# A change to a kernel

A Trainium2 kernel in raw Bass. Each change is traced through the code before it is run; then its result is given, and at the end why.

## The inputs

From the reference program:

~~~python
D_MODEL = 1024
BATCH = 1
SEQ = 256
DEPTH = 4
HEAD_DIM = 128
N_HEADS = D_MODEL // HEAD_DIM
N_DIFF_HEADS = D_MODEL // (2 * HEAD_DIM)
D_FF = 2816
ROPE_THETA = 500000.0
ROT_DIM = HEAD_DIM // 4
Q_BLOCK = 128
N_MIXERS = 3
EPS = 1e-6
NEG = -1e30
SB_NEG = -1e4
N_SB = (DEPTH + 2) // 3
N_DIFF = (DEPTH + 1) // 3
N_FOX = DEPTH // 3
kernel_name = "hybrid_sb_diff_fox_macaron"
F32 = jnp.float32
_drawn_inputs = setup_inputs
def setup_inputs(seed: int = 0) -> dict:
    key = jax.random.key(seed)
    ks = jax.random.split(key, 13)
    D, F = D_MODEL, D_FF
    x = jax.random.normal(ks[0], (BATCH, SEQ, D), F32)
    norm_g = 1.0 + 0.02 * jax.random.normal(ks[1], (DEPTH, 3, D), F32)
    final_g = 1.0 + 0.02 * jax.random.normal(ks[2], (D,), F32)
    ffn_w_gate = jax.random.normal(ks[3], (DEPTH, 2, D, F), F32) * D ** -0.5
    ffn_w_up = jax.random.normal(ks[4], (DEPTH, 2, D, F), F32) * D ** -0.5
    ffn_w_down = jax.random.normal(ks[5], (DEPTH, 2, F, D), F32) * F ** -0.5
    w_qkv = jax.random.normal(ks[6], (DEPTH, D, 3 * D), F32) * D ** -0.5
    w_o = jax.random.normal(ks[7], (DEPTH, D, D), F32) * D ** -0.5
    diff_lambda = 0.1 * jax.random.normal(ks[8], (N_DIFF, 4, HEAD_DIM), F32)
    diff_subln_g = 1.0 + 0.02 * jax.random.normal(ks[9], (N_DIFF, 2 * HEAD_DIM), F32)
    fox_w_f = jax.random.normal(ks[10], (N_FOX, D, N_HEADS), F32) * 0.5 * D ** -0.5
    fox_b_f = 2.0 + 0.1 * jax.random.normal(ks[11], (N_FOX, N_HEADS), F32)
    return {"x": x, "norm_g": norm_g, "final_g": final_g,
            "ffn_w_gate": ffn_w_gate, "ffn_w_up": ffn_w_up, "ffn_w_down": ffn_w_down,
            "w_qkv": w_qkv, "w_o": w_o,
            "diff_lambda": diff_lambda, "diff_subln_g": diff_subln_g,
            "fox_w_f": fox_w_f, "fox_b_f": fox_b_f}
def setup_inputs(seed=0):
    import zlib
    import numpy as np
    out = dict(_drawn_inputs(seed))
    spreads = {}
    factors = {'final_g': 7.805, 'diff_subln_g': 14.876, 'fox_b_f': 31.064, 'fox_w_f': 8.0}
    for name, (base, spread) in spreads.items():
        noise = np.random.default_rng([zlib.crc32(name.encode()), seed]).standard_normal(out[name].shape)
        drawn = base * np.exp(spread * noise) if base else spread * noise
        out[name] = __import__('jax').numpy.asarray(drawn.astype(out[name].dtype))
    for name, factor in factors.items():
        out[name] = (out[name] * factor).astype(out[name].dtype)
    return out
~~~

## The kernel

This version passes the check below. Parts that the changes do not touch are left out, as marked.

~~~python
import math
from contextlib import ExitStack
import numpy as np
import concourse.bass as bass
from concourse import mybir
F32 = mybir.dt.float32
F32R = mybir.dt.float32r
ALU = mybir.AluOpType
ACT = mybir.ActivationFunctionType
AX_X = mybir.AxisListType.X
P = 128
D, T, FF, DEPTH = 1024, 256, 2816, 4
HD = 128
DT = D // P
TB = T // P
COLS = 256
CHUNK = DT * COLS
HALF = CHUNK // 2
# ... lines 19 to 22 left out
CHUNKS = DEPTH * (2 * FFN_CHUNKS + ATT_CHUNKS)
NORMS = 3 * DEPTH + 1
V_BANK = 2, 3, 2, 0
APART = 1, 2, 0, 3
BANKS = 4
# ... lines 28 to 33 stand in the diff
SCALE = HD ** -0.5
EPS = 1e-6
NEG = -1e30
TRI = T + P
# ... lines 38 to 48 stand in the diff
FFN_ORDER = ([("top", 0), ("bottom", 0)]
             + [x for u in range(1, UNITS) for x in (("top", u), ("bottom", u), ("down", u - 1))]
             + [("down", UNITS - 1)])
def constants():
    c = np.zeros((P, C_END), np.float32)
    a = np.arange(P)
# ... lines 55 to 59 left out
    strict = np.where(a[:, None] < a[None, :], 0.0, NEG)
    causal = np.where(a[None, :] <= a[:, None], 0.0, NEG)
    for at, mask in ((C_STRICT_T, strict), (C_CAUSAL, causal)):
        c[:, at:at + P] = mask
        c[:, at + 2 * P:at + 3 * P] = mask
# ... lines 65 to 76 stand in the diff
    for layer in range(DEPTH):
        for part in range(3):
            att = part == 1
            out.append((layer, 3 * layer + part, chunk, att, layer if att else ffn))
# ... lines 81 to 83 left out
def trunk(nc, stream, x_in, gains, consts, lam_in, subln_in, wf_in, bf_in, final_in, out):
    with ExitStack() as ctx:
        def sb(name, shape, dt=F32):
            return ctx.enter_context(nc.sbuf_tensor(name, shape, dt))
        def sem(name):
            return ctx.enter_context(nc.semaphore(name))
        raw = sb("raw", [P, RAW, CHUNK])
# ... lines 91 to 99 left out
        q_t = sb("q_t", [P, 2, T])
        k_t = sb("k_t", [P, 2, T])
        w_t = sb("w_t", [P, 2, TRI])
        cst = sb("cst", [P, C_END])
# ... lines 104 to 121 left out
        lam_e = sb("lam_e", [P, 2])
        lam = sb("lam", [P, 2])
# ... lines 124 to 129 stand in the diff
        acc = ctx.enter_context(nc.psum_tensor("acc", [P, 4, 512], F32))
        work = ctx.enter_context(nc.psum_tensor("work", [P, 4, 512], F32))
        raw_loaded = [sem(f"raw_loaded{i}") for i in range(RAW)]
        ident_loaded, const_loaded, gain_loaded = sem("ident_loaded"), sem("const_loaded"), sem("gain_loaded")
# ... lines 134 to 142 left out
        mean_ready, r_col_ready = sem("mean_ready"), sem("r_col_ready")
# ... lines 144 to 146 left out
        h_hi_ready, h_split = sem("h_hi_ready"), sem("h_split")
        down_used = sem("down_used")
# ... lines 149 to 155 stand in the diff
        mix_in = sem("mix_in")
        mixed_psum = sem("mixed_psum")
        logw_ready = sem("logw_ready")
        w_ready = sem("w_ready")
        pv_psum = sem("pv_psum")
        raw_half_loaded, hi_half_ready, lo_half_ready = sem("raw_half_loaded"), sem("hi_half_ready"), sem("lo_half_ready")
        osq_ready, ovar_psum, ovar_ready, or_ready, on_ready = (
# ... lines 163 to 168 stand in the diff
        const_ready, idle_ready = sem("const_ready"), sem("idle_ready")
        dve_step, act_step = sem("dve_step"), sem("act_step")
        acc_early, x_early, r_apart_ready = sem("acc_early"), sem("x_early"), sem("r_apart_ready")
        y_ready, stored = sem("y_ready"), sem("stored")
        last_gained_ready, last_ready = sem("last_gained_ready"), sem("last_ready")
        ones = cst[:, C_ONES:C_ONES + P]
        ident = cst[:, C_IDENT:C_IDENT + P]
        later = cst[:, C_LATER:C_LATER + P]
        cum = cst[:, C_CUM:C_CUM + 2 * P]
        strict_t = cst[:, C_STRICT_T:C_STRICT_T + TRI]
# ... lines 179 to 185 stand in the diff
        attn = work[:, 2:4, 0:TRI]
        last_gained = wide_flat[:, 0:HALF_D]
# ... lines 188 to 192 left out
        both = lambda a: a.unsqueeze(1).broadcast_to([a.shape[0], 2, a.shape[1]])
        flat = lambda a: a.rearrange("p a b -> p (a b)")
        halves = lambda ap: ap.rearrange("p (h t) -> p h t", h=2)
# ... lines 196 to 201 left out
        def turned(bank):
# ... lines 203 to 220 left out
        def slot_free(eng, c, turn=0):
# ... lines 222 to 224 left out
            layer, n, c0, att, no = [p for p in phases() if p[2] <= c][-1]
# ... lines 226 to 234 left out
            elif what == "v":
                eng.wait_ge(v_psum, layer * PAIRS + j // 2 * 2 + 2)
            elif what == "o":
                eng.wait_ge(out_used, layer * (PAIRS - 1) + j + 1)
            else:
                eng.wait_ge(qk_psum, 2 * (layer * PAIRS + j) + (what == "k") + 1)
        block = ctx.enter_context(nc.Block())
        @block.sync
# ... lines 243 to 256 stand in the diff
                sp.wait_ge(lo_ready, c - RAW + 1)
                load(c, c)
            for tile, source in ((cst[:, 0:C_IDENT], consts[:, 0:C_IDENT]), (cst[:, C_LATER:], consts[:, C_LATER:]), (lam_q[:], lam_in), (subln[:], subln_in),
                                 (wf[:], wf_in), (bf[:], bf_in), (final_gain[:], final_in)):
                sp.dma_start(tile, source).then_inc(const_loaded, 16)
            rounds = CHUNKS // RAW - PEELED
            with sp.Fori(0, rounds) as turn:
                for k in range(RAW):
                    sp.wait_ge(lo_ready, turn * RAW + ((PEELED - 1) * RAW + k + 1))
                    load(RAW + k, turn * RAW + (PEELED * RAW + k))
            for c in range((rounds + PEELED) * RAW, CHUNKS):
                sp.wait_ge(lo_ready, c - RAW + 1)
                load(c, c)
            for i, bank in enumerate(banks_of(NORMS - 1)):
                cols = slice(bank // TB * HALF_D, (bank // TB + 1) * HALF_D)
                if i == BANKS - 1:
                    sp.wait_ge(last_ready, 1)
                    sp.dma_start(out[:, bank % TB, cols], last_gained).then_inc(stored, 16)
                else:
                    sp.wait_ge(y_ready, i + 1)
                    sp.dma_start(out[:, bank % TB, cols], x_part(bank)).then_inc(stored, 16)
            sp.wait_ge(stored, 16 * BANKS)
        @block.gpsimd
        def _(pool):
# ... lines 281 to 283 left out
            for n in range(NORMS - 1):
                pool.wait_ge(mean_ready, n + 1)
                nc.gpsimd.tensor_tensor(r_col[:, 0:1], mean[:, 0:1], half_neg[:, 0:1], ALU.pow)
                nc.gpsimd.tensor_tensor(r_col[:, 1:2], mean[:, 1:2], half_neg[:, 1:2], ALU.pow).then_inc(r_col_ready, 1)
                if n == 3 * KINDS.index(DIFF) + 1:
                    pool.wait_ge(ovar_ready, PAIRS)
                    nc.gpsimd.tensor_tensor(r_apart[:, 0:1], mean_apart[:, 0:1], half_neg[:, 0:1], ALU.pow)
                    nc.gpsimd.tensor_tensor(r_apart[:, 1:2], mean_apart[:, 1:2], half_neg[:, 1:2],
                                            ALU.pow).then_inc(r_apart_ready, 1)
            for tb in range(TB):
                pool.wait_ge(mean_ready, NORMS + tb)
                nc.gpsimd.tensor_tensor(r_col[:, tb:tb + 1], mean[:, tb:tb + 1], half_neg[:, tb:tb + 1],
                                        ALU.pow).then_inc(r_col_ready, 1)
        @block.scalar
        def _(act):
# ... lines 299 to 303 left out
            def hi(c, turn=0):
                act.wait_ge(raw_loaded[c % RAW], 16 * (c // RAW + 1) + turn * (16 * RING // RAW))
                slot_free(act, c, turn)
                nc.scalar.activation(w_hi[:, c % RING, :], raw[:, c % RAW, :], ACT.Copy).then_inc(hi_ready, 1)
            def first_hi(half):
                if half == 0:
                    act.wait_ge(raw_half_loaded, 16)
                    nc.scalar.activation(w_hi[:, 0, 0:HALF], raw[:, 0, 0:HALF], ACT.Copy).then_inc(hi_half_ready, 1)
                else:
                    act.wait_ge(raw_loaded[0], 16)
                    nc.scalar.activation(w_hi[:, 0, HALF:], raw[:, 0, HALF:], ACT.Copy).then_inc(hi_ready, 1)
                    split[0] = 1
            def split_to(c):
                while split[0] <= min(c, CHUNKS - 1):
                    hi(split[0])
                    split[0] += 1
            def ffn(layer, n, c0, _, f):
                split_to(c0 + (4 if n else 3))
                def hidden_hi(u, turn):
                    act.wait_ge(h_psum, u + 1 + turn * 2)
                    nc.scalar.activation(m_hi[:, u % 2 * 2:u % 2 * 2 + 2, :], halves(unit_bank(u, 0)),
                                         ACT.Copy).then_inc(h_hi_ready, 1)
                def step(s, c, turn):
# ... lines 327 to 336 left out
                    if s == 0:
                        act.wait_ge(r_col_ready, n + 1)
# ... lines 339 to 351 left out
            def attention(layer, n, c0, _, kind):
                first = layer * PAIRS
                kind = KINDS[layer]
                def values(j):
                    split_to(c0 + ATT_ORDER.index(("v", j)) + 3)
                    act.wait_ge(v_psum, first + j + 1)
                    if j == 0:
                        act.wait_ge(r_col_ready, n + 1)
                    half, tb = j // TB, j % TB
                    nc.scalar.activation(v[:, tb, half * HALF_D:(half + 1) * HALF_D], work[:, V_BANK[j], :],
                                         ACT.Identity, scale=r_col[:, tb:tb + 1]).then_inc(v_ready, 1)
                act.preload_act_table_set("natural_log_exp_and_others")
                values(0)
                values(1)
# ... lines 366 to 371 stand in the diff
                    own_step()
                    nc.scalar.activation(fg[:, 1], fg[:, 1], ACT.Exp, scale=-1.0).then_inc(act_step, 1)
# ... lines 374 to 377 left out
                def weights(b):
                    if kind == STICK:
                        act.wait_ge(logw_ready, KINDS[:layer].count(STICK) * PAIRS + b - first + 1)
                        nc.scalar.activation(w_t[:], s_b, ACT.Exp).then_inc(w_ready, 1)
                    else:
                        maps = 1 if kind == DIFF else 2
                        act.wait_ge(mixed_psum, b + 1)
                        nc.scalar.activation(w_t[:, 0:maps], attn[:, 0:maps], ACT.Copy).then_inc(w_ready, 1)
                def mix(b):
                    act.wait_ge(pv_psum, b + 1)
                    slot = 2 * (b % 2)
                    if kind != DIFF:
                        nc.scalar.activation(m_hi[:, slot:slot + 2, :], halves(work[:, 0, :]),
                                             ACT.Copy).then_inc(mix_hi_ready, 1)
                        return
                    if b == first + PAIRS - 1:
# ... lines 394 to 398 left out
                        nc.scalar.activation(scratch[:, 2, 0:2 * T], work[:, 0, :], ACT.Square).then_inc(osq_ready, 1)
                        return
                    nc.scalar.activation(head_out, work[:, 0, :], ACT.Copy)
                    nc.scalar.activation(scratch[:, 2, 0:2 * T], work[:, 0, :], ACT.Square).then_inc(osq_ready, 1)
# ... lines 403 to 454 left out
            def gained_hi(n, bank):
                act.wait_ge(turned_ready, BANKS * n + bank + 1)
                nc.scalar.activation(xg_part(xg_hi, bank), turned_gained(bank), ACT.Copy).then_inc(xg_hi_ready, 1)
            def next_input(n):
# ... lines 459 to 477 left out
                else:
                    for i in range(BANKS):
                        square_sum(n, i)
                    act.wait_ge(last_gained_ready, 1)
# ... lines 482 to 487 stand in the diff
            for phase in phases():
                (attention if phase[3] else ffn)(*phase)
                next_input(phase[1] + 1)
        @block.vector
        def _(dve):
            split = [0]
            own = [0]
            def done(ins):
                own[0] += 1
                ins.then_inc(dve_step, 1)
                dve.wait_ge(dve_step, own[0])
            def lo(c, turn=0):
                dve.wait_ge(hi_ready, c + 1 + turn * RING)
                nc.vector.tensor_tensor(w_lo[:, c % RING, :], raw[:, c % RAW, :], w_hi[:, c % RING, :].bitcast(F32),
                                        ALU.subtract).then_inc(lo_ready, 1)
            def first_lo(half):
                if half == 0:
                    dve.wait_ge(hi_half_ready, 1)
                    nc.vector.tensor_tensor(w_lo[:, 0, 0:HALF], raw[:, 0, 0:HALF], w_hi[:, 0, 0:HALF].bitcast(F32),
                                            ALU.subtract).then_inc(lo_half_ready, 1)
                else:
                    dve.wait_ge(hi_ready, 1)
                    nc.vector.tensor_tensor(w_lo[:, 0, HALF:], raw[:, 0, HALF:], w_hi[:, 0, HALF:].bitcast(F32),
                                            ALU.subtract).then_inc(lo_ready, 1)
                    split[0] = 1
            def split_to(c):
                while split[0] <= min(c, CHUNKS - 1):
                    lo(split[0])
                    split[0] += 1
# ... lines 517 to 520 left out
            def norm_diag(n):
                dve.wait_ge(r_col_ready, n + 1)
                for tb in range(TB):
                    ins = nc.vector.tensor_scalar(r_diag[:, tb * P:(tb + 1) * P], ident, r_col[:, tb:tb + 1], None,
                                                  ALU.mult)
                ins.then_inc(r_diag_ready, 1)
            def norm_row(n):
                dve.wait_ge(r_row_psum, n // 3 + 1)
                nc.vector.tensor_copy(r_row[:], acc[:, 1, 0:T]).then_inc(r_row_ready, 1)
# ... lines 530 to 536 stand in the diff
                                            m_hi[:, u % 2 * 2:u % 2 * 2 + 2, :].bitcast(F32),
                                            ALU.subtract).then_inc(h_split, 1)
                def step(s, c, turn):
# ... lines 540 to 549 left out
                    if s == 0:
                        dve.wait_ge(r_col_ready, n + 1)
                    for tb in range(TB):
                        dve.wait_ge(silu_ready, u * TB + tb + 1 + turn * 4)
# ... lines 554 to 559 stand in the diff
                        body(turn)
                    split[0] = c0 + 3 * (UNITS - 2) - 1 + RING
                hidden_lo(f * UNITS + UNITS - 1, 0)
                split_to(c0 + FFN_CHUNKS + 1)
            def attention(layer, n, c0, _, kind):
                kind = KINDS[layer]
                first = layer * PAIRS
                if layer == 0:
                    dve.wait_ge(const_loaded, 16 * 7)
                split_to(c0 + 2)
                norm_mean(n)
                norm_diag(n)
                split_to(c0 + 3)
                norm_row(n)
                split_to(c0 + 4)
# ... lines 575 to 580 stand in the diff
                    done(nc.vector.tensor_tensor(lam[:, 0:1], lam_e[:, 0:1], lam_e[:, 1:2], ALU.subtract))
                    done(nc.vector.tensor_scalar(lam[:, 1:2], lam[:, 0:1], LAM_INIT, None, ALU.add))
                if kind == FOX:
# ... lines 584 to 590 left out
                    nc.vector.scalar_tensor_tensor(out=flat(fg[:, 3]), in0=flat(fg[:, 0]), scalar=0.0,
                                                   in1=flat(fg[:, 2]), op0=ALU.min,
                                                   op1=ALU.subtract).then_inc(logf_ready, 1)
# ... lines 594 to 602 left out
                def forget_bias():
                    for pair in range(PAIRS):
                        dve.wait_ge(bias_psum, pair + 1)
                        for h in range(2):
                            bank = work[:, 1 if pair % 2 else 3, h * T:(h + 1) * T]
                            head = 2 * pair + h
                            nc.vector.tensor_tensor(wide[:, head, 0:P], causal[:, 0:P], bank[:, 0:P], ALU.subtract)
                            ins = nc.vector.tensor_tensor(wide[:, head, P:TRI], causal[:, P:TRI], bank, ALU.subtract)
                        ins.then_inc(bias_ready, 1)
                    dve.wait_ge(bias_ready, PAIRS)
                def scale_qk(dst, bank, count, scale):
                    dve.wait_ge(qk_psum, count)
# ... lines 615 to 625 stand in the diff
                    nc.vector.tensor_tensor(s_b, s_a, attn, ALU.subtract).then_inc(logw_ready, 1)
                def mix(b):
                    slot = 2 * (b % 2)
                    dve.wait_ge(mix_hi_ready, b + 1)
                    nc.vector.tensor_tensor(m_lo[:, slot:slot + 2, :], halves(work[:, 0, :]),
                                            m_hi[:, slot:slot + 2, :].bitcast(F32),
                                            ALU.subtract).then_inc(mix_ready, 1)
# ... lines 633 to 636 left out
                def sub_norm(b):
                    dve.wait_ge(or_ready, b - first + 1)
                    nc.vector.tensor_tensor(halves(head_out), halves(head_out), both(scratch[:, 2, 0:T]),
                                            ALU.mult).then_inc(on_ready, 1)
# ... lines 641 to 662 left out
                def early_update(i):
                    if i < BANKS - 1:
                        dve.wait_ge(acc_early, i + 1)
                    else:
                        dve.wait_ge(out_used, (layer + 1) * (PAIRS - 1))
                    nc.vector.tensor_tensor(x_part(i), acc[:, i, :], x_part(i), ALU.add).then_inc(x_early, 1)
                def mask(a):
                    j = a - first
                    dve.wait_ge(scores_psum, a + 1)
                    if kind == STICK:
                        nc.vector.tensor_tensor(s_a, attn, both(strict_t), ALU.add).then_inc(scores_ready, 1)
# ... lines 674 to 686 left out
                    nc.vector.tensor_scalar(neg_max[:], row_max[:], -1.0, None, ALU.mult).then_inc(scores_ready, 1)
# ... lines 688 to 710 left out
                for j in range(PAIRS + 1):
                    a, b = first + j, first + j - 1
                    if j < PAIRS:
                        q_chunk = c0 + ATT_ORDER.index(("q", j))
                        if kind != DIFF or j == 0:
                            split_to(q_chunk + 3)
                        if not (kind == DIFF and j == 2):
                            scale_qk(q_t, 0, 2 * a + 1, SCALE)
                        split_to(q_chunk + 3)
# ... lines 720 to 726 stand in the diff
                            split_to(q_chunk + 4)
                    if kind == STICK and j in (2, 4):
                        log_weights(b)
                    if j < PAIRS:
                        scale_qk(k_t, 1, 2 * a + 2, 1.0)
# ... lines 732 to 738 stand in the diff
                        mix(b)
                    if j == PAIRS and kind == DIFF:
                        early_update(0)
                        early_update(1)
                        apart_split(b)
# ... lines 744 to 749 stand in the diff
                            split_to(q_chunk + (5 if j == 1 else 4))
                        sub_norm(b)
                        if j == 2:
                            split_to(q_chunk + 5)
# ... lines 754 to 766 left out
            def update(n, i, scale):
                bank = banks_of(n)[i]
                dve.wait_ge(acc_ready, BANKS * (n - 1) + i + 1)
                if n == 3 * KINDS.index(DIFF) + 2:
                    dve.wait_ge(r_apart_ready, 1)
                    dve.wait_ge(x_early, i + 1)
                    nc.vector.scalar_tensor_tensor(out=x_part(bank), in0=work[:, APART[i], :],
                                                   scalar=r_apart[:, bank % TB:bank % TB + 1], in1=x_part(bank),
                                                   op0=ALU.mult, op1=ALU.add).then_inc(x_updated, 1)
                    return
                nc.vector.scalar_tensor_tensor(out=x_part(bank), in0=acc[:, bank, :], scalar=scale, in1=x_part(bank),
                                               op0=ALU.mult, op1=ALU.add).then_inc(x_updated, 1)
            def gained(n, bank):
                by_row = gain[:, n, bank // TB * FIRST_KS:(bank // TB + 1) * FIRST_KS]
                dve.wait_ge(turned_psum, BANKS * n + bank + 1)
                nc.vector.tensor_tensor(turned_gained(bank), turned(bank),
                                        by_row.unsqueeze(2).broadcast_to([P, FIRST_KS, P]),
                                        ALU.mult).then_inc(turned_ready, 1)
            def gained_lo(n, bank):
                dve.wait_ge(xg_hi_ready, BANKS * n + bank + 1)
                nc.vector.tensor_tensor(xg_part(xg_lo, bank), turned_gained(bank), xg_part(xg_hi, bank).bitcast(F32),
                                        ALU.subtract).then_inc(xg_ready, 1)
# ... lines 789 to 829 left out
            def final_output(tb, half):
                dve.wait_ge(r_col_ready, NORMS + tb)
                part = x_part(TB * half + tb)
                nc.vector.scalar_tensor_tensor(out=part, in0=part, scalar=r_col[:, tb:tb + 1],
                                               in1=final_gain[:, half * HALF_D:(half + 1) * HALF_D],
                                               op0=ALU.mult, op1=ALU.mult).then_inc(y_ready, 1)
            def final_gained():
                dve.wait_ge(x_updated, BANKS * (NORMS - 1))
                nc.vector.tensor_tensor(last_gained, x_part(3), final_gain[:, HALF_D:], ALU.mult).then_inc(last_gained_ready, 1)
# ... lines 839 to 844 left out
        def _(pe):
            def product(dst, a_hi, a_lo, b_hi, b_lo, start, stop, skip=False):
# ... lines 847 to 856 stand in the diff
            def contract_bank(c, slot, bank, first, last, dst=None):
                dst = acc[:, bank, :] if dst is None else dst
                tokens = slice(bank % TB * P, (bank % TB + 1) * P)
                cols = slice(bank // TB * HALF_D, (bank // TB + 1) * HALF_D)
                for t in range(2):
                    ins = product(dst, m_hi[:, slot + t, tokens], m_lo[:, slot + t, tokens],
# ... lines 863 to 882 left out
            def norm_row(n):
                pe.wait_ge(r_diag_ready, n // 3 + 1)
                nc.tensor.matmul(acc[:, 1, 0:T], ones, r_diag[:], start=True, stop=True).then_inc(r_row_psum, 1)
            def ffn(layer, n, c0, _, f):
                def gate_up(u, tb, c, ks):
                    tokens = slice(tb * P, (tb + 1) * P)
# ... lines 889 to 898 left out
                def gate_up_rest(u, tb, c, ks):
                    tokens = slice(tb * P, (tb + 1) * P)
# ... lines 901 to 906 left out
                def very_first_step(u):
# ... lines 908 to 910 left out
                    pe.wait_ge(ident_loaded, 16)
# ... lines 912 to 992 left out
            def attention(layer, n, c0, _, kind):
                kind = KINDS[layer]
                first = layer * PAIRS
                if layer == 0:
                    pe.wait_ge(const_loaded, 16 * 7)
                def values(js):
                    half = js[0] // 2
                    for part in range(2):
                        c = c0 + ATT_ORDER.index(("v", 2 * half + part))
                        pe.wait_ge(lo_ready, c + 1)
                        for j in js:
                            tokens = slice(j % TB * P, (j % TB + 1) * P)
                            if half == 0:
                                pe.wait_ge(xg_ready, BANKS * n + TB * part + j + 1)
                            for k in range(part * FIRST_KS, (part + 1) * FIRST_KS):
                                ins = product(work[:, V_BANK[j], :], xg_hi[:, k, tokens], xg_lo[:, k, tokens],
                                              wide_chunk(w_hi, c)[:, k % FIRST_KS, :],
                                              wide_chunk(w_lo, c)[:, k % FIRST_KS, :], start=k == 0, stop=k == DT - 1)
                            if part:
                                ins.then_inc(v_psum, 1)
                            elif j == 0:
                                turn_part(n, 3)
                def lambda_sums():
# ... lines 1016 to 1037 stand in the diff
                    nc.tensor.matmul(work[:, 3, 8:16], ones, fg[:, 3, 0, :], start=True, stop=False)
                    nc.tensor.matmul(work[:, 3, 8:16], cum[:, 0:P], fg[:, 3, 1, :], start=False,
                                     stop=True).then_inc(cum_psum, 1)
                def forget_bias(pairs):
                    pe.wait_ge(lf_wide_ready, 1)
                    for pair in pairs:
                        if pair == 1:
                            pe.wait_ge(qk_ready, 2 * first + 2)
# ... lines 1046 to 1053 left out
                def scores(a):
                    pe.wait_ge(qk_ready, 2 * a + 2)
# ... lines 1056 to 1066 left out
                def mixed(b):
                    pe.wait_ge(mix_in, b + 1)
                    for h in range(1 if kind == DIFF else 2):
                        bank = work[:, 2 + h, :]
                        if kind == STICK:
                            nc.tensor.matmul(bank[:, 0:TRI], later, s_c[:, h, :], start=True, stop=True)
                            ins = nc.tensor.matmul(bank[:, P:T], ones, s_c[:, h, T:TRI], start=False, stop=True,
                                                   skip_group_check=True)
                        else:
                            for at in range(0, TRI, P):
                                ins = nc.tensor.transpose(bank[:, at:at + P], s_a[:, h, at:at + P], ident)
                    ins.then_inc(mixed_psum, 1)
                def weighted_values(b):
                    pe.wait_ge(w_ready, b + 1)
                    for h in range(2):
                        bank, cols = work[:, 0, h * T:(h + 1) * T], slice((2 * (b - first) + h) * HD, (2 * (b - first) + h + 1) * HD)
                        w = w_t[:, 0 if kind == DIFF else h, :]
                        nc.tensor.matmul(bank, v[:, 0, cols], w[:, 0:T], start=True, stop=True)
                        ins = nc.tensor.matmul(bank[:, P:T], v[:, 1, cols], w[:, T:TRI], start=False, stop=True,
                                               skip_group_check=True)
                    ins.then_inc(pv_psum, 1)
                def output_squares(j):
                    pe.wait_ge(osq_ready, j)
                    nc.tensor.matmul(work[:, 3, 0:T], ones, scratch[:, 2, 0:T], start=True, stop=False)
                    nc.tensor.matmul(work[:, 3, 0:T], ones, scratch[:, 2, T:2 * T], start=False,
                                     stop=True).then_inc(ovar_psum, 1)
                def output(j, banks=(0, 1, 2, 3)):
                    c, b = c0 + ATT_ORDER.index(("o", j)), first + j
                    if banks[0] == 0:
                        pe.wait_ge(lo_ready, c + 1)
                        pe.wait_ge(mix_ready, b + 1)
                    if j == PAIRS - 1:
                        contract_last(c, 2 * (b % 2), n + 1)
                        return
                    if kind == DIFF and j == PAIRS - 2:
                        for bank in banks:
                            ins = contract_bank(c, 2 * (b % 2), bank, False, True)
                            ins.then_inc(acc_early if bank < BANKS - 1 else out_used, 1)
                        return
                    ins = contract_pair(c, 2 * (b % 2), j == 0, banks)
                    if banks[-1] == 3:
                        ins.then_inc(out_used, 1)
                def apart_squares():
                    pe.wait_ge(osq_ready, PAIRS)
                    for tb in range(TB):
                        for h in range(2):
                            at = h * T + tb * P
# ... lines 1114 to 1116 left out
                def output_apart():
# ... lines 1118 to 1121 left out
                    for i in range(BANKS):
                        if i == BANKS - 1:
                            pe.wait_ge(ovar_ready, PAIRS)
                        contract_bank(c, 2 * (b % 2), i, True, True, work[:, APART[i], :]).then_inc(acc_ready, 1)
# ... lines 1126 to 1129 left out
                for j in range(PAIRS):
# ... lines 1131 to 1134 left out
                    if j >= 2:
                        pe.wait_ge(osq_ready, j - 1) if kind == DIFF else pe.wait_ge(mix_ready, b)
# ... lines 1137 to 1143 left out
                    head_projection(c, 0, 1)
                    if kind == FOX and j == 1:
                        pe.wait_ge(bias_ready, PAIRS)
                    head_projection(c + 1, 1, 0)
                    if j == 0 and kind == FOX:
# ... lines 1149 to 1163 stand in the diff
                        values((3,))
                        if kind == FOX:
                            forget_bias((2, 3))
                            pe.wait_ge(bias_ready, 3)
                        if layer == 0:
                            pe.wait_ge(lam_exp, 1)
# ... lines 1170 to 1187 stand in the diff
                before, between = ((), (0, 1)) if kind == STICK else ((0, 1), (2,)) if kind == DIFF else ((0,), (1,))
                if before:
                    output(PAIRS - 2, before)
                mixed(last)
                output(PAIRS - 2, between)
# ... lines 1193 to 1201 left out
def kernel(x, norm_g, final_g, ffn_w_gate, ffn_w_up, ffn_w_down, w_qkv, w_o,
# ... lines 1203 to 1207 left out
    stream = np.empty((CHUNKS, P, CHUNK), np.float32)
# ... lines 1209 to 1211 left out
    half = lambda i: slice(i * HALF_D, (i + 1) * HALF_D)
    quarter = lambda w, i: wide_rows(w[half(i % 2), half(i // 2)])
    both = lambda a, b, i, u: wide_rows(np.concatenate([w[half(i), u * COLS:(u + 1) * COLS] for w in (a, b)], 1))
    chunks = []
    for layer in range(DEPTH):
        for part in range(3):
# ... lines 1218 to 1227 left out
        stream[c] = chunk
# ... lines 1229 to 1237 left out
        "wf": tiles(np.asarray(fox_w_f)[0]),
# ... lines 1239 to 1247 left out
~~~

## The check

Each version is built for the chip and then run in the instruction-level simulator with its race detector on. The run must end, and the outputs must be finite and agree with the reference within bounds. A version can fail by a data race, a semaphore race, a deadlock, NaN or inf, wrong values, a read of memory that it has not written, or a refusal by the build. The simulator fills memory that was never written with NaN and refuses most reads of bytes that still belong to an earlier tile.

## Change 1, to the kernel above

~~~diff
--- before.py
+++ after.py
@@ -28,6 +28,7 @@
 HALF_D = D // 2
 FIRST_KS = DT // 2
 PEELED = 4
+CONSTS = 7
 IDLE_TURNS = 8
 RAW = 3
 RING = 6
@@ -38,11 +39,12 @@
 ROWS = slice(0, P), slice(P, TRI)
 STICK, DIFF, FOX = range(3)
 KINDS = [i % 3 for i in range(DEPTH)]
+LAM_INIT = 0.8 - 0.6 * math.exp(-0.3 * KINDS.index(DIFF))
 ROT = 32
-LAM_INIT = 0.8 - 0.6 * math.exp(-0.3 * KINDS.index(DIFF))
 C_ONES, C_IDENT, C_LATER, C_CUM = 0, 128, 256, 384
-C_STRICT_T, C_CAUSAL, C_COS, C_SIN, C_ROT = 640, 1024, 1408, 1664, 1920
-C_END = 1952
+C_STRICT_T, C_CAUSAL, C_COS, C_SIN = 640, 1024, 1408, 1664
+C_END = 1920
+HALVES_SWAPPED = [(i + ROT // 2) % ROT for i in range(ROT)]
 ATT_ORDER = ([("v", 0), ("v", 1), ("q", 0), ("k", 0), ("v", 2), ("v", 3), ("q", 1), ("k", 1)]
              + [x for j in range(2, PAIRS) for x in (("q", j), ("k", j), ("o", j - 2))]
              + [("o", PAIRS - 2), ("o", PAIRS - 1)])
@@ -65,12 +67,9 @@
     half = ROT // 2
     inv = np.float32(500000.0) ** (-np.arange(half, dtype=np.float32) * np.float32(2.0) / np.float32(ROT))
     ang = (np.arange(T, dtype=np.float32)[:, None] * inv[None, :].astype(np.float32)).astype(np.float64).T
-    for at, f in ((C_COS, np.cos), (C_SIN, np.sin)):
-        c[0:half, at:at + T] = f(ang)
+    for at, f, sign in ((C_COS, np.cos, 1.0), (C_SIN, np.sin, -1.0)):
+        c[0:half, at:at + T] = sign * f(ang)
         c[half:ROT, at:at + T] = f(ang)
-    for m in range(half):
-        c[m + half, C_ROT + m] = -1.0
-        c[m, C_ROT + m + half] = 1.0
     return c
 def phases():
     out, chunk, ffn = [], 0, 0
@@ -124,6 +123,8 @@
         subln = sb("subln", [P, 2])
         subln_s = sb("subln_s", [P, 2])
         wf = sb("wf", [P, DT, 8])
+        wf_hi = sb("wf_hi", [P, DT, 8], F32R)
+        wf_lo = sb("wf_lo", [P, DT, 8], F32R)
         bf = sb("bf", [P, 8])
         fg = sb("fg", [P, 4, TB, 8])
         cum_col = sb("cum_col", [P, TB, 8])
@@ -149,7 +150,7 @@
         out_used = sem("out_used")
         v_psum, v_ready = sem("v_psum"), sem("v_ready")
         qk_psum, qk_ready = sem("qk_psum"), sem("qk_ready")
-        rope_in, rope_psum = sem("rope_in"), sem("rope_psum")
+        rope_in = sem("rope_in")
         scores_psum = sem("scores_psum")
         scores_ready = sem("scores_ready")
         exp_ready = sem("exp_ready")
@@ -163,6 +164,7 @@
             sem("osq_ready"), sem("ovar_psum"), sem("ovar_ready"), sem("or_ready"), sem("on_ready"))
         mix_hi_ready, mix_ready = sem("mix_hi_ready"), sem("mix_ready")
         lam_in_ready, lam_psum, lam_exp, lam_ready = sem("lam_prod"), sem("lam_psum"), sem("lam_exp"), sem("lam_ready")
+        wf_hi_ready, wf_ready = sem("wf_hi_ready"), sem("wf_ready")
         f_psum, f_ready, f_ln, logf_ready = sem("f_psum"), sem("f_ready"), sem("f_ln"), sem("logf_ready")
         cum_psum, lf_wide_ready, bias_psum, bias_ready = (
             sem("cum_psum"), sem("lf_wide_ready"), sem("bias_psum"), sem("bias_ready"))
@@ -179,7 +181,6 @@
         causal = cst[:, C_CAUSAL:C_CAUSAL + TRI]
         cos = cst[0:ROT, C_COS:C_COS + T]
         sin = cst[0:ROT, C_SIN:C_SIN + T]
-        rot = cst[0:ROT, C_ROT:C_ROT + ROT]
         xg_hi, xg_lo = xg[:, 0], xg[:, 1]
         wide_flat = wide[:].rearrange("p a b -> p (a b)")
         squares = [wide_flat[:, (BANKS + i) * HALF_D:(BANKS + i + 1) * HALF_D] for i in range(2)]
@@ -243,14 +244,11 @@
         def _(sp):
             def load(c, chunk):
                 sp.dma_start(raw[:, c % RAW, :], stream[chunk]).then_inc(raw_loaded[c % RAW], 16)
-            sp.dma_start(cst[:, C_IDENT:C_LATER], consts[:, C_IDENT:C_LATER]).then_inc(ident_loaded, 16)
             for half in range(2):
                 cols = slice(half * HALF_D, (half + 1) * HALF_D)
                 sp.dma_start(x[:, :, cols], x_in[:, :, cols]).then_inc(x_loaded[half], 16)
                 if half == 0:
                     sp.dma_start(gain[:], gains).then_inc(gain_loaded, 16)
-                part = slice(half * HALF, (half + 1) * HALF)
-                sp.dma_start(raw[:, 0, part], stream[0, :, part]).then_inc(raw_loaded[0] if half else raw_half_loaded, 16)
             for c in range(1, RAW):
                 load(c, c)
             for c in range(RAW, PEELED * RAW):
@@ -366,6 +364,9 @@
                 if layer == 0:
                     act.wait_ge(lam_psum, 1)
                     nc.scalar.activation(lam_e[:], work[:, 3, 0:2], ACT.Exp).then_inc(lam_exp, 1)
+                if layer == 0:
+                    act.wait_ge(const_loaded, 16 * CONSTS)
+                    nc.scalar.activation(wf_hi[:], wf[:], ACT.Copy).then_inc(wf_hi_ready, 1)
                 if kind == FOX:
                     act.wait_ge(f_ready, 1)
                     nc.scalar.activation(fg[:, 1], fg[:, 0], ACT.Abs).then_inc(act_step, 1)
@@ -482,6 +483,10 @@
                     act.wait_ge(r_col_ready, NORMS + 1)
                     nc.scalar.activation(last_gained, last_gained, ACT.Identity,
                                          scale=r_col[:, 1:2]).then_inc(last_ready, 1)
+            act.dma_start(cst[:, C_IDENT:C_LATER], consts[:, C_IDENT:C_LATER]).then_inc(ident_loaded, 16)
+            for half in range(2):
+                part = slice(half * HALF, (half + 1) * HALF)
+                act.dma_start(raw[:, 0, part], stream[0, :, part]).then_inc(raw_loaded[0] if half else raw_half_loaded, 16)
             act.wait_ge(const_ready, 1)
             nc.scalar.activation(warm[:], half_neg[:, 0:1], ACT.Silu)
             next_input(0)
@@ -530,7 +535,9 @@
             def ffn(layer, n, c0, _, f):
                 split_to(c0 + 2)
                 norm_mean(n)
-                split_to(c0 + 4)
+                if n == 0:
+                    dve.wait_ge(r_col_ready, 1)
+                split_to(c0 + (4 if n else 3))
                 def hidden_lo(u, turn):
                     dve.wait_ge(h_hi_ready, u + 1 + turn * 2)
                     nc.vector.tensor_tensor(m_lo[:, u % 2 * 2:u % 2 * 2 + 2, :], halves(unit_bank(u, 0)),
@@ -554,6 +561,8 @@
                         nc.vector.scalar_tensor_tensor(out=h_sb[u % 2][tb], in0=unit_bank(u, tb)[:, COLS:2 * COLS],
                                                        scalar=r_col[:, tb:tb + 1], in1=silu_sb[tb], op0=ALU.mult,
                                                        op1=ALU.mult).then_inc(h_ready, 1)
+                    if s == 0:
+                        split_to(c0 + 4)
                     split_next(2)
                 for turns, body in ffn_steps(step, c0):
                     with dve.Fori(0, turns) as turn:
@@ -575,6 +584,9 @@
                 if layer == 0:
                     lp = lam_q[:].rearrange("p (a b) -> p a b", b=2)
                     nc.vector.tensor_tensor(lam_p[:], lp[:, :, 0], lp[:, :, 1], ALU.mult).then_inc(lam_in_ready, 1)
+                if layer == 0:
+                    dve.wait_ge(wf_hi_ready, 1)
+                    nc.vector.tensor_tensor(wf_lo[:], wf[:], wf_hi[:].bitcast(F32), ALU.subtract).then_inc(wf_ready, 1)
                 if kind == DIFF:
                     nc.vector.tensor_scalar(subln_s[:], subln[:], 1.0 - LAM_INIT, None, ALU.mult)
                     dve.wait_ge(lam_exp, 1)
@@ -615,11 +627,12 @@
                     nc.vector.scalar_tensor_tensor(out=dst[:], in0=halves(work[:, bank, :]), scalar=scale,
                                                    in1=both(r_row[:]), op0=ALU.mult,
                                                    op1=ALU.mult).then_inc(rope_in if kind == DIFF else qk_ready, 1)
-                def rotate(dst, bank, k):
+                def rotate(dst, k):
                     turned = wide[0:ROT, 0:2, 0:T]
-                    dve.wait_ge(rope_psum, k)
+                    dve.wait_ge(rope_in, k)
+                    done(nc.vector.stream_shuffle(turned, dst[0:ROT], HALVES_SWAPPED))
                     nc.vector.tensor_tensor(dst[0:ROT], dst[0:ROT], both(cos), ALU.mult)
-                    done(nc.vector.tensor_tensor(turned, halves(work[0:ROT, bank, :]), both(sin), ALU.mult))
+                    done(nc.vector.tensor_tensor(turned, turned, both(sin), ALU.mult))
                     nc.vector.tensor_tensor(dst[0:ROT], dst[0:ROT], turned, ALU.add).then_inc(qk_ready, 1)
                 def log_weights(b):
                     dve.wait_ge(mixed_psum, b + 1)
@@ -720,7 +733,7 @@
                         if kind == FOX and j == 0:
                             forget_cums()
                         if kind == DIFF:
-                            rotate(q_t, 0, 2 * j + 1)
+                            rotate(q_t, 2 * j + 1)
                         if kind == STICK and j in (1, 3):
                             log_weights(b)
                         if kind == STICK or kind == DIFF and j < 2 or kind == FOX and j != 1:
@@ -732,7 +745,7 @@
                         if kind == FOX and j == 1:
                             split_to(q_chunk + 4)
                         if kind == DIFF:
-                            rotate(k_t, 1, 2 * j + 2)
+                            rotate(k_t, 2 * j + 2)
                         if kind == FOX and j == 0:
                             forget_bias()
                     if j and kind != DIFF:
@@ -744,6 +757,7 @@
                         early_update(2)
                         early_update(3)
                         apart_mean()
+                        dve.wait_ge(r_apart_ready, 1)
                     elif j and kind == DIFF:
                         sub_norm_mean(b)
                         if j < PAIRS:
@@ -847,10 +861,10 @@
                 nc.tensor.matmul(dst, a_hi, b_hi, start=start, stop=False, skip_group_check=skip)
                 nc.tensor.matmul(dst, a_hi, b_lo, start=False, stop=False, skip_group_check=skip)
                 return nc.tensor.matmul(dst, a_lo, b_hi, start=False, stop=stop, skip_group_check=skip)
-            def project(dst, c, col, row_of=None):
+            def project(dst, c, col, between=None):
                 for k in range(DT):
-                    if row_of is not None and k == DT // 2:
-                        norm_row(row_of)
+                    if between is not None and k == DT // 2:
+                        between()
                     ins = product(dst, proj(w_hi, c)[:, k, col:col + P], proj(w_lo, c)[:, k, col:col + P],
                                   xg_hi[:, k, :], xg_lo[:, k, :], start=k == 0, stop=k == DT - 1)
                 return ins
@@ -1016,22 +1030,18 @@
                     pe.wait_ge(lam_in_ready, 1)
                     nc.tensor.matmul(work[:, 3, 0:2], ones, lam_p[:], start=True, stop=True).then_inc(lam_psum, 1)
                 def forget_logits():
+                    pe.wait_ge(wf_ready, 1)
                     for tb in range(TB):
+                        tokens = slice(tb * P, (tb + 1) * P)
                         for k in range(DT):
-                            for part in (xg_hi, xg_lo):
-                                ins = nc.tensor.matmul(
-                                    work[:, 3, tb * 8:(tb + 1) * 8], part[:, k, tb * P:(tb + 1) * P].bitcast(F32),
-                                    wf[:, k, :], start=k == 0 and part is xg_hi, stop=k == DT - 1 and part is xg_lo)
+                            ins = product(work[:, 3, tb * 8:(tb + 1) * 8], xg_hi[:, k, tokens], xg_lo[:, k, tokens],
+                                          wf_hi[:, k, :], wf_lo[:, k, :], start=k == 0, stop=k == DT - 1)
                     ins.then_inc(f_psum, 1)
-                def head_projection(c, bank, h):
+                def head_projection(c, bank, h, between=None):
                     pe.wait_ge(lo_ready, c + 1)
-                    ins = project(work[:, bank, h * T:(h + 1) * T], c, h * P)
+                    ins = project(work[:, bank, h * T:(h + 1) * T], c, h * P, between)
                     if h:
                         ins.then_inc(qk_psum, 1)
-                def rotate(t, bank, j, k):
-                    pe.wait_ge(rope_in, 2 * j + k)
-                    nc.tensor.matmul(work[0:ROT, bank, :], rot, flat(t[0:ROT]), start=True,
-                                     stop=True).then_inc(rope_psum, 1)
                 def forget_cums():
                     pe.wait_ge(logf_ready, 1)
                     nc.tensor.matmul(work[:, 3, 0:8], cum[:, 0:P], fg[:, 3, 0, :], start=True, stop=True)
@@ -1149,15 +1159,15 @@
                         forget_cums()
                     if j == 0 and layer == 0:
                         lambda_sums()
-                    if kind == DIFF:
-                        rotate(q_t, 0, j, 1)
-                    if j:
+                    if j and (kind != DIFF or j == 1):
                         mixed(b)
-                    head_projection(c + 1, 1, 1)
+                    def first_values():
+                        pe.wait_ge(qk_ready, 2 * a + 1)
+                        weighted_values(b)
+                    between = None if kind != DIFF or j == 0 else first_values if j == 1 else lambda: mixed(b)
+                    head_projection(c + 1, 1, 1, between)
                     if j == 0:
                         values((2,))
-                        if kind == DIFF:
-                            rotate(k_t, 1, j, 2)
                         if kind == FOX:
                             forget_bias((0, 1))
                         pe.wait_ge(qk_ready, 2 * a + 1)
@@ -1170,18 +1180,19 @@
                         pe.wait_ge(v_ready, first + 3)
                         scores(a)
                         continue
-                    pe.wait_ge(qk_ready, 2 * a + 1)
-                    weighted_values(b)
-                    if kind == DIFF:
-                        rotate(k_t, 1, j, 2)
-                    if kind == DIFF:
+                    if kind != DIFF or j > 1:
+                        pe.wait_ge(qk_ready, 2 * a + 1)
+                        weighted_values(b)
+                    if kind == DIFF and j == 1:
+                        output_squares(1)
+                        head_projection(c0 + ATT_ORDER.index(("q", 2)), 0, 0)
+                    elif kind == DIFF:
+                        output(j - 2, (0,))
                         output_squares(j)
-                    if kind == DIFF and j == 1:
-                        head_projection(c0 + ATT_ORDER.index(("q", 2)), 0, 0)
-                    if j == 2:
+                        if j == 2:
+                            output(0, (1, 2, 3))
+                    elif j == 2:
                         output(0)
-                    if kind == DIFF and j == 3:
-                        output(1, (0,))
                     scores(a)
                 last = first + PAIRS - 1
                 output(PAIRS - 3, (1, 2, 3) if kind == DIFF else (0, 1, 2, 3))
~~~

### Trace

1. Hunks in order.
 - `CONSTS = 7`; `LAM_INIT` moves; `C_ROT` is dropped, `C_END` becomes 1920, and `HALVES_SWAPPED` is a 32-entry list.
 - `constants()` negates the sine in rows 0 to 15.
 - `wf_hi` and `wf_lo` (F32R, [128, 8, 8]) and semaphores `wf_hi_ready` and `wf_ready` are new. `rope_psum` and `rot` go.
 - The identity DMA and both chunk 0 halves move from SP to ACT.
 - ACT copies `wf` to `wf_hi` in layer 0; DVE subtracts into `wf_lo`.
 - DVE `ffn` waits `r_col_ready` at n == 0 and splits chunk 4 after step 0.
 - DVE `rotate` uses `stream_shuffle` into `wide[0:32, 0:2, 0:256]`.
 - DVE waits `r_apart_ready` after `apart_mean()`.
 - PE: `project` takes `between`; `forget_logits` uses `product`; PE `rotate` goes. In DIFF, `mixed`, `weighted_values`, `output_squares` and `output` change order.

2. Constants. `C_SIN + T` = 1664 + 256 = 1920 = `C_END`, so nothing is cut off. The old matrix gave out[m] = -t[m+16] and out[m+16] = t[m]. The list gives turned[m] = t[(m+16) % 32], and the sine is negative for m < 16 only, with the cosine's sign 1.0 in both halves. Products match: -t[m+16]·sin and t[m]·sin. This assumes the shuffle's list names the source of each output; for a swap of halves the list is its own inverse, so either convention gives the same values.

3. DVE `rotate`. Who writes `dst` before the shuffle? `scale_qk` increments `rope_in`, and DIFF occurs once (`KINDS` = 0, 1, 2, 0), so targets 1, 2, 3, 4... follow the scaling order. The q of pair 2 is scaled elsewhere, in a left-out line; its old wait also came through `rope_in`. The shuffle is wrapped in `done`, so it has read `dst` before `tensor_tensor(dst[0:ROT], ... cos)` overwrites it, and `turned` is complete before it is multiplied in place. The second `done` precedes the add, which reads `turned`. The `dst * cos` result is earlier in the in-order Vector queue than the instruction waited for. Both operands are SBUF, 32 partitions from 0, float32, shape [32, 2, 256]. The Trainium skill lists `STREAM_SHUFFLE` as a 1× Vector op and gives no rule that these shapes break.

4. Does the next rotation overwrite `turned` while the previous add reads it? The new rotation waits for a `rope_in` posted by a later `scale_qk` on the same strict FIFO queue. That closes the reuse.

5. DMAs on ACT. The Trainium skill says that ACT issues HWDGE DMAs like SP. `raw_loaded[0]` now gets 16 from ACT and later 16s from SP. Can they mix? SP's load of chunk 3 waits `lo_ready` ≥ 1, posted by `first_lo(1)`, which waits `hi_ready` ≥ 1, which follows `act.wait_ge(raw_loaded[0], 16)`. So the first sixteen are complete. The first half is read after `raw_half_loaded` and before that same `lo_ready`. The two loads cannot overlap. The three transfers precede all visible ACT compute waits, so ACT does not wait on its own unissued DMA.

6. Identity readers. `const_loaded` still gets seven transfers: two of `cst`, then `lam_q`, `subln`, `wf`, `bf`, `final_gain`; 16 * 7 = 112. DVE's `norm_diag` reads `ident` without its own wait, but it follows results of PE work behind `pe.wait_ge(ident_loaded, 16)`. The semaphore and destination slice are unchanged.

7. New wf handshake. ACT waits 112, copies, and posts `wf_hi_ready`; DVE waits 1, subtracts, posts `wf_ready`; PE waits it before `forget_logits`. Is there a cycle? ACT must first pass `values(1)` and `lam_psum`. `lam_psum` needs `lam_in_ready`, posted by DVE just above its new wait. PE reaches `lambda_sums` after v0, v1, q0, k0, chunks c0 to c0+3; DVE has already done `split_to(c0 + 4)`. ACT's `values(1)` splits through c0 + 1 + 3 = c0+4 before its `v_psum` wait. `norm_row` is also behind DVE by then. The cycle is absent.

8. `product` in `forget_logits` takes F32R operands on both sides, 8 moving columns, and output columns 0 to 7 then 8 to 15 of work bank 3. The second group's start clears bits of the finished first group, not its data, so it is harmless. The two new buffers are 256 bytes each per partition and `cst` loses 128; growth is small.

9. DVE `ffn` at n == 0. `r_col_ready` ≥ 1 needs Pool, which needs `mean_ready` ≥ 1 for `norm_mean(0)` just before. Chunks 0 to 2 are split by then, and Pool needs no chunk. Step 0 needs unit 0, chunks 0 and 1. `split_to(c0 + 4)` sits before `split_next(2)`, so the counter continues at 5 as it did; for n > 0 it does nothing.

10. `dve.wait_ge(r_apart_ready, 1)`: Pool is at n = 4, past `mean_ready` ≥ 5, waiting `ovar_ready` ≥ 4. `apart_mean()` precedes the wait; its body is left out, but Pool's existing wait is met by its mean. No Pool wait needs later DVE work.

11. PE, DIFF, j = 1. `mixed(0)` stands before `head_projection(c + 1, 1, 1, between)`. Halfway through work bank 1 columns 256 to 511, PE waits `qk_ready` ≥ 2a+1 and writes bank 0. DVE has read bank 0 by that count. Does DVE's q rotation need this k projection? In the printed order `scale_qk(q_t...)`, `rotate(q_t...)` precede `scale_qk(k_t...)`, so no. ACT's `w_ready` needs `mixed_psum`, already posted. Could ACT first need k1's ring slot? k1 is index 7, so only splitting index 13 needs it; DVE reaches 11 in this trip. ACT's loop is left out, but nothing printed asks for 13.
 The open group in bank 1 keeps its bits, since bank 0 and bank 2 starts clear other banks.

12. j = 2 and 3. `mixed(b)` moves into k's second half, writing bank 2; `weighted_values(b)` follows `qk_ready`. Then `output(j-2, (0,))` precedes `output_squares(j)`. It waits `mix_ready` for pair j-2. Does that need the later squares? Printed DVE order in trip j-1 is `sub_norm_mean`, then `sub_norm` for pair j-2; the split lines are left out, and `output_squares(j)` serves pair j-1. No printed line makes pair j-2 wait on it. Its chunk o0 is index 10, within DVE's 11.
 Bank coverage: pair 0 gets (0,) then (1,2,3) with `out_used` on bank 3; pair 1 gets (0,) at j = 3 and (1,2,3) after the loop. No bank is doubled or lost.

13. Removed PE waits. In DIFF, the bank 0 overwrites by `weighted_values` and by the q2 and q3 projections are still behind `qk_ready` or `osq_ready`; bank 1 is behind `qk_ready` 2a+2 in `scores`. `values((3,))` into bank 0 keeps `pe.wait_ge(qk_ready, 2 * a + 1)`. For q2, `output_squares(1)` waits `osq_ready`, whose Square is ACT's last read of bank 0.

14. `project`'s fourth argument changed from a number to a callable. Printed callers pass `between` as None or a function. Any other caller stands in left-out lines, so that cannot be settled here.

15. Weighing. No printed fault survives. The riskiest new access is the early `output(j - 2, (0,))` ahead of the squares; its `mix_ready` wait is fed by pair j-2's chain, which DVE's printed order places in the previous trip. The in-place rotation is closed by the `done` around the shuffle. Remaining doubt lies in left-out split lines and callers of `project`. The forecast is that the version passes.

Verdict before the run: it passes the check (chance of passing: 77 in 100).

### Result

The version passed the check. It also gave the right result on a Trainium2 chip.

## Why change 1 passed

A near version failed with a data race:

~~~text
PsumBankConflict: PSUM bank conflict (core 0): Activation READ(work) and the earlier PE WRITE(work) both use PSUM bank 4, partitions 0-31, and nothing orders them: the earlier instruction is PE instruction #3529 and engine Activation is only synchronized with PE instructions through #3524.
Prior Instruction I-5893 :  PE Matmult out=[dt.float32@work_set:[[2048, 128], [1, 256]]] in=[dt.float32r@xg_set+2304:[[4096, 128], [1, 256]], dt.float32r@w_hi_set+6400:[[12288, 128], [1, 128]]] start_tensor_calc=False stop_tensor_calc=False tile_size=(128, 128) tile_position=(0, 0) 
[cut]
~~~

From that version to this one:

~~~diff
--- before.py
+++ after.py
@@ -1160,7 +1160,11 @@
                     if j == 0 and layer == 0:
                         lambda_sums()
-                    if j and kind != DIFF:
+                    if j and (kind != DIFF or j == 1):
                         mixed(b)
-                    head_projection(c + 1, 1, 1, (lambda: mixed(b)) if j and kind == DIFF else None)
+                    def first_values():
+                        pe.wait_ge(qk_ready, 2 * a + 1)
+                        weighted_values(b)
+                    between = None if kind != DIFF or j == 0 else first_values if j == 1 else lambda: mixed(b)
+                    head_projection(c + 1, 1, 1, between)
                     if j == 0:
                         values((2,))
@@ -1177,8 +1181,10 @@
                         scores(a)
                         continue
-                    pe.wait_ge(qk_ready, 2 * a + 1)
-                    weighted_values(b)
+                    if kind != DIFF or j > 1:
+                        pe.wait_ge(qk_ready, 2 * a + 1)
+                        weighted_values(b)
                     if kind == DIFF and j == 1:
-                        head_projection(c0 + ATT_ORDER.index(("q", 2)), 0, 0, lambda: output_squares(1))
+                        output_squares(1)
+                        head_projection(c0 + ATT_ORDER.index(("q", 2)), 0, 0)
                     elif kind == DIFF:
                         output(j - 2, (0,))
~~~

The easiest place to break is work bank 0 in DIFF at j = 1. `weighted_values(b)` fills it, ACT's `mix` reads it twice, and the projection of q2 then overwrites it. The printed code keeps the order with `output_squares(1)` before `head_projection(c0 + ATT_ORDER.index(("q", 2)), 0, 0)`. Its `pe.wait_ge(osq_ready, j)` waits for the Square, ACT's second read of the bank on an in-order queue.

The near version passed `lambda: output_squares(1)` as `between`, so `project` called it only at `k == DT // 2`. Products k = 0 to 3 were issued without that wait. The message fits: bank 4 is likely `work[:, 0]`, since `acc` has four banks. The moving operand `xg_set+2304` is 2048 + 256, `xg_lo` at k = 1. `w_hi_set+6400` is 3 × 2048 + 256, ring slot 3 at k = 1. Three products per k make this the fifth matmul of the projection, so #3529 is five past #3524, likely the last matmul of `weighted_values`, which posts `pv_psum`.

The rule comes from the message: two engines on one PSUM bank and quadrant must be ordered. The Trainium skill's PSUM page says the same. `first_values` keeps `pe.wait_ge(qk_ready, 2 * a + 1)` ahead of its bank 0 writes, while the open projection fills bank 1.

The trace in hindsight. The forecast was right. Step 13 decided it: "For q2, `output_squares(1)` waits `osq_ready`, whose Square is ACT's last read of bank 0" is exactly the protection that the near version delayed. Step 11 closes the new place of `weighted_values`. Step 15 ranked `output(j - 2, (0,))` as the riskiest access, while the near version's run points to the q2 projection. Step 14's doubt about left-out callers of `project` and the left-out split lines of steps 11 and 12 are settled for this version by the simulator's pass; the right result on the chip is separate evidence. Step 10 rested partly on the left-out body of `apart_mean`.

To carry over. When a wait-carrying call is moved into a callback inside a PSUM projection, check which matmuls are issued before the callback and whether another engine may still be reading the bank they write.
